# A change to a kernel

A Trainium2 kernel in raw Bass. Each change is traced through the code before it is run; then its result is given, and at the end why.

## The inputs

From the reference program:

~~~python
D_MODEL = 1024
BATCH = 1
SEQ = 128
DEPTH = 2
DEC_BATCH = 1
DEC_SEQ = 256
PAST_LEN = 128
GRID_W = 64
N_MIXERS = 2
N_RWKV_LAYERS = (DEPTH + 1) // 2
N_NA_LAYERS = DEPTH // 2
HEAD_DIM = 64
N_HEADS = D_MODEL // HEAD_DIM
DECAY_LORA = 64
ICLR_LORA = 64
GATE_LORA = 128
WIN_ROWS = 8
WIN_COLS = 16
N_GROUPS = 4
EXPERTS_PER_GROUP = 4
N_EXPERTS = N_GROUPS * EXPERTS_PER_GROUP
TOP_K_IN_GROUP = 2
D_EXPERT = 256
N_MOD = 6
NORM_EPS = 1e-6
GN_EPS = 64e-5
ATTN_BLOCK = 128
kernel_name = 'bidir_rwkv7_natten_hmoe_step'
~~~

The reference program's inputs, by name, type and shape:

~~~text
x_prompt: float32 [1, 128, 1024]
x_sample: float32 [1, 256, 1024]
c: float32 [1, 1024]
state_rwkv: float32 [1, 1, 2, 16, 64, 64]
cache_na_k: float32 [1, 1, 128, 16, 64]
cache_na_v: float32 [1, 1, 128, 16, 64]
c_ctx: float32 [1024]
norm_mix: float32 [2, 1024]
norm_ffn: float32 [2, 1024]
ada_w: float32 [2, 1024, 6144]
ada_b: float32 [2, 6144]
rwkv_mu: float32 [1, 6, 1024]
rwkv_w_r: float32 [1, 1024, 1024]
rwkv_w_k: float32 [1, 1024, 1024]
rwkv_w_v: float32 [1, 1024, 1024]
rwkv_w_o: float32 [1, 1024, 1024]
rwkv_w0: float32 [1, 2, 1024]
rwkv_w1: float32 [1, 2, 1024, 64]
rwkv_w2: float32 [1, 2, 64, 1024]
rwkv_a0: float32 [1, 2, 1024]
rwkv_a1: float32 [1, 2, 1024, 64]
rwkv_a2: float32 [1, 2, 64, 1024]
rwkv_g1: float32 [1, 1024, 128]
rwkv_g2: float32 [1, 128, 1024]
rwkv_k_k: float32 [1, 1024]
rwkv_k_a: float32 [1, 1024]
rwkv_r_k: float32 [1, 16, 64]
rwkv_lnx_g: float32 [1, 1024]
rwkv_lnx_b: float32 [1, 1024]
na_w_qkv: float32 [1, 1024, 3072]
na_w_o: float32 [1, 1024, 1024]
na_rpb: float32 [1, 16, 15, 31]
moe_w_grp: float32 [2, 1024, 4]
moe_b_grp: float32 [2, 4]
moe_w_exp: float32 [2, 1024, 16]
moe_b_exp: float32 [2, 16]
moe_w1: float32 [2, 16, 1024, 256]
moe_w3: float32 [2, 16, 1024, 256]
moe_w2: float32 [2, 16, 256, 1024]
final_norm: float32 [1024]
~~~

## The kernel

This version passes the check below. Parts that the changes do not touch are left out, as marked.

~~~python
from contextlib import ExitStack
import numpy as np
import concourse.bass as bass
from concourse import mybir
F32 = mybir.dt.float32
BF16 = mybir.dt.bfloat16
I32 = mybir.dt.int32
ALU = mybir.AluOpType
ACT = mybir.ActivationFunctionType
AX = mybir.AxisListType
P = 128
D = 1024
DC = D // P
CTX, LAT = 128, 256
# ... lines 15 to 40 left out
S_Y, S_PF, S_PB, S_AF, S_AB, S_R, S_K, S_V, S_NKK = range(9)
NSLAB = 9
def constants():
# ... lines 44 to 66 left out
    for i, l in enumerate(LEVELS):
        m = 1 << l
        for d in range(2):
            early = [n for n in range(P) if (n // m) % 2 == d]
            for j, n in enumerate(early):
# ... lines 72 to 88 left out
    out["c_count"] = np.concatenate([np.tile(s, (P, 1)), s[:, None] + P * np.arange(2 * NT) + 1,
                                     np.tile(BT * np.arange(1.0, THRESHOLDS + 1), (P, 1)),
                                     np.tile([float(b) for pair in PAIR for b in pair] + [-1.0], (P, 1))], 1)
    return {k: np.ascontiguousarray(v, dtype=np.float32) for k, v in out.items()}
class Kernel:
    def __init__(self, nc, a, ctx):
# ... lines 95 to 102 left out
        self.ws = sb("ws", [P, 2 * 4864])
# ... lines 104 to 122 left out
        self.ones16 = self.slab[:, S_NKK, 0:88].bitcast(BF16)
        spare = self.slab[:, S_K:S_NKK + 1, DC * T:SLAB].bitcast(I32)
# ... lines 125 to 128 left out
        self.side = [self.slab[:, i, D:D + PIECE] for i in (S_PB, S_AF, S_K, S_V, S_NKK, S_PF)]
# ... lines 130 to 148 left out
    def act3(self, s):
        return self.slab[:, s, 0:DC * T].rearrange("p (c t) -> p c t", c=DC)
# ... lines 151 to 156 left out
def add_pieces(k):
# ... lines 158 to 182 left out
    def experts(layer):
        return [block_piece(n, layer, b) for s, pair in enumerate(PAIR) if s != SIDE
                for n in ("moe_w1", "moe_w3", "moe_w2") for b in pair if b < NE]
# ... lines 186 to 196 left out
    slot, before = n % NS, n - NS
# ... lines 198 to 219 left out
def phase_inputs(k):
# ... lines 221 to 226 left out
    x3 = k.act3(S_Y)
# ... lines 228 to 297 left out
class Norm:
    ACT_PART, POOL_PART, DVE_PART = (0, 2, 4, 6), (1, 3, 5), (7,)
    SQ = 5000
    def __init__(self, k, name, x_slab, h_slab, tmp_slab, v_gain, mod_at, banks):
# ... lines 302 to 305 left out
        self.x, self.h, self.tmp = k.act3(x_slab), k.act3(h_slab), k.act3(tmp_slab)
# ... lines 307 to 357 left out
    def shift_act(self, act, part):
        act.wait_ge(self.gained, 1)
        for c in part:
# ... lines 361 to 364 left out
    def shift_on(self, eng, ops, part):
        eng.wait_ge(self.gained, 1)
        for c in part:
# ... lines 368 to 376 left out
def phase_ada(k):
# ... lines 378 to 383 left out
    norm = Norm(k, "mix0", S_Y, S_PF, S_NKK, V_NMIX, 0, (2, 3))
    squares = k.act3(S_AF)
# ... lines 386 to 440 left out
def phase_rwkv_project(k):
# ... lines 442 to 447 left out
    h, both = k.act3(S_PF), k.act3(S_PB)
    MU = [0, 1, 4, 5, 2, 3]
    mix = [k.act3(i) for i in (S_AF, S_AB, S_Y, S_AF, S_AB, S_AF)]
    FREE = [0, 0, 0, 8, 9, 11]
    r3, k3, v3 = k.act3(S_R), k.act3(S_K), k.tok3(S_V)
    t1, t2 = k.ws[:, RATES_T:RATES_T + T], k.ws[:, RATES_T + T:RATES_T + 2 * T]
    lora_in = k.sem("lora_in")
    zeros, zero_ok, zero_out = k.slab[:, S_NKK, 0:512], k.sem("zero_ok"), k.sem("zero_out")
# ... lines 456 to 594 left out
ADA = [(0, j) for j in range(4, 12)] + [(1, j) for j in range(12)]
ADA_SLOTS = (5, 0, 1, 2)
def load_ada(k, eng, i):
    n, half = divmod(i, 2)
    layer, j = ADA[n]
    src = k.a["ada_w"][layer].rearrange("(c p) n -> p c n", p=P)[:, 4 * half:4 * half + 4, 512 * j:512 * j + 512]
    eng.dma_start(k.ring[:, ADA_SLOTS[i % 4], :].rearrange("p (c n) -> p c n", c=4), src).then_inc(k.ada_in[i % 4], 16)
def phase_scan(k):
    nc = k.nc
    WORDS = 4864
    k.taken += 1 + NS
    def pair(name):
        return [k.sem(f"scan_{name}{d}") for d in range(2)]
    exp_ar, exp_kb, exp_rest, staged, rate_ok, first_ok, tmp_ok, rest_ok = (pair(n) for n in ("exp_ar", "exp_kb", "exp_rest", "staged", "rate_ok", "first_ok", "tmp_ok", "rest_ok"))
    a_done, a_ok, t_done, t_ok, x_done, x_ok, xt_done, xt_ok = (
        pair(n) for n in ("a_done", "a_ok", "t_done", "t_ok", "x_done", "x_ok", "xt_done", "xt_ok"))
    r_done, r_ok, u_done, u_ok, y_done, y_ok = (pair(n) for n in ("r_done", "r_ok", "u_done", "u_ok", "y_done", "y_ok"))
    half_done, half_ok, late_done, u_all = (pair(n) for n in ("half_done", "half_ok", "late_done", "u_all"))
    khat_ok, kt_done, kt_ok, s_done, s_copied, s_out, s_step, s_ok = (
        pair(n) for n in ("khat_ok", "kt_done", "kt_ok", "s_done", "s_copied", "s_out", "s_step", "s_ok"))
    band_ok, band_out, x_in = (pair(n) for n in ("band_ok", "band_out", "x_in"))
    small_in, solved, z_ok, z_out = (k.sem("scan_" + n) for n in ("small_in", "solved", "z_ok", "z_out"))
    LV = len(LEVELS)
    TILE = [(0, 0), (1, 2), (2, 1)]
    SPREAD = [(c, e) for c in range(2) for e in range(2)]
    def at(step, q, per, local):
        return q * per + (4 * per * step + local)
    ROUNDS = [(step, q) for step in range(3) for q in range(4)]
    LAST = ROUNDS[-1]
    def place(r, d):
        return ROUNDS[r][1], TILE[ROUNDS[r][0]][d], r % 2
    ada_mul, ada_ok, sel_done, sel_ok, mod_ok = (k.sem("scan_" + n) for n in ("ada_mul", "ada_ok", "sel_done", "sel_ok", "mod_ok"))
    MOD_PAIRS = len(ADA) // 2
    z_done, z_read, scanned, mid_ok, centred = (pair(n) for n in ("z_done", "z_read", "scanned", "mid_ok", "centred"))
    kk_scaled, kk_ready, kk_squared, kk_summed, kk_floored, kk_rooted, kk_inverse, cast_done, nkk_ok, state_turned, state_ok, edges_ok, edge_zero = (
# ... lines 630 to 635 stand in the diff
    rate_in = [k.ws[:, RATES_T + T * i:RATES_T + T * i + T] for i in range(2)]
    lora = k.slab[:, S_Y, 0:2 * D]
    reset = k.ws[:, RESET:RESET + NT * (P + 1)]
    norm2, norm, inverse = (k.ws[:, NORMS + 48 * i:NORMS + 48 * i + 48] for i in range(3))
    mid = [k.ws[:, MIDS + 24 * d:MIDS + 24 * d + 24] for d in range(2)]
    state = [k.ws[0:HD, at:at + D] for at in STATE]
    k3, kk, sq = k.act3(S_K), k.act3(S_NKK), k.act3(S_AF)
    sums = k.psum[:, 1, T:T + 48]
    def z_bank(d, i):
        return k.psum[:, 4 * d + 3 * (i % 2), 0:T]
    def norms_of(v, b):
        return v[:, 6 * BATCH[b][0]:6 * BATCH[b][1]]
    class Dir:
        def __init__(self, d):
            w = k.ws[:, WORDS * d:WORDS * (d + 1)]
            lent = k.ring[:, 3 + d, :]
            self.ars, self.kbs = [], []
            for x in (w, lent):
                self.ars.append(x[:, 0:512].rearrange("p (c g t) -> p c g t", c=2, g=2))
                self.kbs.append(x[:, 512:1024].rearrange("p (g c t) -> p g c t", g=2, c=2))
            self.tmp = lent[:, 1024:1280].rearrange("p (c t) -> p c t", c=2)
            self.rate = lent[:, 1280:1536].rearrange("p (c t) -> p c t", c=2)
            self.s = self.s_ctx = lent[:, 1536:1664].rearrange("p (c n) -> p c n", c=2)
            self.s0 = lent[:, 1664:1792].rearrange("p (c n) -> p c n", c=2)
            self.square = lent[0:64, 1792:2048].rearrange("p (i j) -> p i j", i=16)
            self.ak = w[:, 1024:2048].rearrange("p (e c g t) -> p e c g t", e=2, c=2, g=2)
            self.ab = w[:, 2048:3072].rearrange("p (e c g t) -> p e c g t", e=2, c=2, g=2)
            self.x = w[:, 3072:3584].rearrange("p (u t) -> p u t", u=4)
            self.kt = w[:, 3072:3584].rearrange("p (g c f) -> p g c f", g=2, c=2)
            self.xt = w[:, 3584:4096].rearrange("p (u t) -> p u t", u=4)
            self.t1 = w[:, 4096:4352].rearrange("p (u n) -> p u n", u=4)
            self.r = self.t1
            self.u = w[:, 4352:4608].rearrange("p (u n) -> p u n", u=4)
            self.band = lent[:, 1280:1536].rearrange("p (u n) -> p u n", u=4)
            self.v = w[:, 4608:4864].rearrange("p (c e n) -> p c e n", c=2, e=2)
            self.rows = w[:, 4096:4608]
            self.p = k.p4((S_PF, S_PB)[d])
            self.a = k.act3((S_AF, S_AB)[d])
# ... lines 674 to 676 left out
            self.late = slice(64, 128) if d == 0 else slice(0, 64)
            self.early = slice(0, 64) if d == 0 else slice(64, 128)
            spots = k.a["bands"][d].rearrange("(u n) -> u n", u=4)
# ... lines 680 to 684 left out
    D2 = [Dir(0), Dir(1)]
# ... lines 686 to 689 left out
    band_blocks = (k.a["bands"].rearrange("d (b n) -> (d b) n", n=1040)[:, 0:1024]
                   .rearrange("b (i n) -> b i n", i=16)[:, :, 0:16])
    @k.block()
    def _(block):
        @block.tensor
        def _(pe):
# ... lines 696 to 711 left out
            def bands(r, part):
                odd = r % 2
                if part:
                    pe.wait_ge(band_half, r + 1)
                for d, b in enumerate(D2):
                    if part == 0:
                        pe.wait_ge(first_ok[d], 2 * r + 2)
                    for c in range(2):
                        for e in range(2):
                            h = (e + part) % 2
                            rows, toks = slice(64 * e, 64 * e + 64), slice(64 * h, 64 * h + 64)
                            sides = (b.ars[odd][rows, c, 0, toks], b.kbs[odd][rows, 1, c, toks])
                            at = 256 * d + 64 * (2 * e + c)
                            last = nc.tensor.matmul(k.psum[toks, 6, at:at + 64], sides[d], sides[1 - d], start=True, stop=True)
                last.then_inc((band_half, band_done)[part], 1)
            def modulate(m):
                for n in (2 * m, 2 * m + 1):
                    to_rows = slice(2, 34) if n % 2 == 0 else slice(0, 32)
                    for half in range(2):
                        i = 2 * n + half
                        pe.wait_ge(k.ada_in[i % 4], 16 * (i // 4 + 1))
                        w = k.ring[:, ADA_SLOTS[i % 4], :].rearrange("p (c n) -> p c n", c=4)
                        for c in range(4):
                            last = nc.tensor.matmul(k.psum[32 * c:32 * c + 32, 2, :], k.silu_c[:, 4 * half + c, to_rows], w[:, c, :],
                                                    start=i % 4 == 0, stop=i % 4 == 3)
                        last.then_inc(ada_mul, 1)
# ... lines 738 to 743 left out
            def rates_in(lo, hi):
                for i in range(lo, hi):
                    kind, c = Z[i]
                    if i >= 2:
                        for d in range(2):
                            pe.wait_ge(z_read[d], i - 1)
                    for d in range(2):
                        rows = slice(HD * d, HD * d + HD)
                        nc.tensor.matmul(z_bank(d, i), lora[rows, D * kind + c * P:D * kind + c * P + P], rate_in[kind][rows, :],
                                         start=True, stop=True).then_inc(z_done[d], 1)
            def sum_squares(lo, hi):
                for c in range(lo, hi):
                    pe.wait_ge(kk_squared, c + 1)
                    for n in range(NT):
                        last = nc.tensor.matmul(sums[:, 6 * c + 2 * n:6 * c + 2 * n + 2], sq[:, c, P * n:P * n + P], k.headsum[:, H - 2:H],
                                                start=True, stop=True)
                    last.then_inc(kk_summed, 1)
            def casts(lo, hi):
                for c in range(lo, hi):
                    if c >= 2:
                        pe.wait_ge(nkk_ok, c - 1)
                    for n in range(NT):
                        for e in range(2):
                            at = 6 * c + 2 * n + e
                            last = nc.tensor.matmul(k.psum[HD * e:HD * e + HD, (1, 5)[c % 2], P * n:P * n + P],
                                                    inverse[:, at:at + 1].to_broadcast([P, HD]), k.ident[:], start=True, stop=True)
                    last.then_inc(cast_done, 1)
            rates_in(0, 2)
            sum_squares(0, 2)
            rates_in(2, 6)
            pe.wait_ge(kk_floored, 1)
            sum_squares(2, 4)
            pe.wait_ge(kk_inverse, 1)
            casts(0, 2)
            for part in range(2):
                bands(0, part)
            pe.wait_ge(nkk_ok, 1)
            sum_squares(4, 7)
# ... lines 782 to 788 stand in the diff
            casts(4, 6)
            rates_in(14, 16)
            casts(6, DC)
            for d in range(2):
                pe.wait_ge(z_read[d], len(Z))
# ... lines 794 to 803 stand in the diff
                r = 4 * step + q
                for d, b in enumerate(D2):
                    pe.wait_ge(rest_ok[d], 2 * r + 2)
                    pe.wait_ge(y_ok[d], 2 * r + 2)
                    if 1 <= r <= 4:
                        pe.wait_ge(s_copied[d], r)
# ... lines 810 to 815 stand in the diff
                    if r == 0:
                        pe.wait_ge(state_ok, d + 1)
                    if d == 1:
                        for n in range(2):
                            pe.wait_ge(band_ok[n], min(r + 2, len(ROUNDS)))
                    pairs(b, odd, 0, a_done[d])
                for i, l in enumerate(LEVELS):
                    for d, b in enumerate(D2):
                        if i == 0:
                            pe.wait_ge(x_in[d], 32 * r + 32)
                            pe.wait_ge(a_ok[d], 4 * r + 2)
                        else:
                            pe.wait_ge(x_ok[d], LV * r + i)
                        for u in range(4):
                            last = nc.tensor.matmul(k.psum[:, b.bank, 64 * u:64 * u + 64], b.ab[:, u // 2, u % 2, 0, :],
                                                    b.halves(b.x[:, u:u + 1, :], l)[:, 0, :, d, :], start=True, stop=True)
                        last.then_inc(t_done[d], 1)
                    for d, b in enumerate(D2):
                        pe.wait_ge(t_ok[d], LV * r + i + 1)
                        if i:
                            pe.wait_ge(xt_ok[d], LV * r + i)
                        for u in range(4):
                            last = nc.tensor.matmul(k.psum[:, b.bank + 1, 64 * u:64 * u + 64], b.xt[:, u, :], b.t1[:, u, :],
                                                    start=True, stop=True)
                        last.then_inc(x_done[d], 1)
                    turn_x(r, i)
                if step < 2:
                    for d, b in enumerate(D2):
                        pe.wait_ge(khat_ok[d], 2 * r + 2)
                        for g in range(2):
                            for c in range(2):
                                last = nc.tensor.transpose(k.psum[:, b.bank + 3, P * (2 * g + c):P * (2 * g + c) + P],
                                                           b.kbs[odd][:, g, c, :], k.ident[:])
                        last.then_inc(kt_done[d], 1)
                for d in range(2):
                    pe.wait_ge(staged[d], 2 * r + 2)
# ... lines 852 to 858 left out
                for d, b in enumerate(D2):
                    for c, e in SPREAD:
                        last = nc.tensor.matmul(k.psum[:, b.bank + e, 64 * c:64 * c + 64], b.ak[:, e, c, 0, :], b.v[:, c, e, :],
# ... lines 862 to 869 left out
                def y_values(d):
# ... lines 871 to 873 left out
                    for c, e in SPREAD:
                        rows = slice(64 * e, 64 * e + 64)
                        nc.tensor.matmul(k.psum[rows, b.bank + 3 * e, P * c:P * c + P], b.v[:, c, e, :], b.ak[:, e, c, 1, :],
# ... lines 877 to 886 left out
                for u in range(4):
                    for d, b in enumerate(D2):
                        last = nc.tensor.matmul(k.psum[b.late, b.bank + 1, 64 * u:64 * u + 64], b.ab[b.early, u // 2, u % 2, 0, b.late],
                                                b.u[b.early, u, :], start=True, stop=True)
# ... lines 891 to 897 left out
                for u in range(4):
                    for d, b in enumerate(D2):
                        last = nc.tensor.matmul(k.psum[b.late, b.bank + 2, 256 + 64 * u:256 + 64 * u + 64], b.xt[b.late, u, b.late],
                                                b.r[b.late, u, :], start=True, stop=True)
# ... lines 902 to 916 left out
                if r + 2 < len(ROUNDS):
                    bands(r + 2, 0)
                for d, b in enumerate(D2):
                    for c, e in SPREAD:
                        rows = slice(64 * e, 64 * e + 64)
                        out = k.psum[rows, b.bank + 3 * e, P * c:P * c + P]
                        last = nc.tensor.matmul(out, b.u[:, 2 * e + c, :], b.ab[:, e, c, 1, :], start=False, stop=c == 1)
                    last.then_inc(y_done[d], 1)
                if r + 2 < len(ROUNDS):
                    bands(r + 2, 1)
                if r + 1 < MOD_PAIRS:
                    modulate(r + 1)
        @block.scalar
        def _(act):
            def exps(d, q, n, odd, which):
                b = D2[d]
                inc, exc = (b.p[:, bass.ds(2 * q, 2), bass.ds(n, 1), lo:lo + P].squeeze(2) for lo in (1, 0))
# ... lines 934 to 938 left out
            def band_copy(r):
                act.wait_ge(band_done, r + 1)
                for d, b in enumerate(D2):
                    nc.scalar.copy(b.band.rearrange("p u n -> p (u n)"), k.psum[:, 6, 256 * d:256 * d + 256]).then_inc(band_ok[d], 1)
            def rows_copy(m):
                act.wait_ge(ada_mul, 4 * m + 4)
                nc.scalar.copy(D2[0].rows, k.psum[:, 2, :]).then_inc(ada_ok, 1)
            def mod_copy(m):
                layer, j = ADA[2 * m]
                act.wait_ge(sel_done, m + 1)
                nc.scalar.copy(k.mod[:, 48 * layer + 4 * j:48 * layer + 4 * j + 8, :].rearrange("p (b t) s -> p b t s", b=2),
                               k.psum[:, 2, 0:16].rearrange("p (t b s) -> p b t s", t=4, b=2)).then_inc(sel_ok, 1)
            def sigmoids(lo, hi):
                for i in range(lo, hi):
                    kind, c = Z[i]
                    for d, b in enumerate(D2):
                        act.wait_ge(z_done[d], i + 1)
                        if kind == 0:
                            nc.scalar.activation(b.p[:, c, :, 1:P + 1], z_bank(d, i).rearrange("p (n t) -> p n t", n=NT), ACT.Sigmoid,
                                                 bias=k.vec[:, V_W0 + 8 * d + c:V_W0 + 8 * d + c + 1]).then_inc(z_read[d], 1)
                        else:
                            nc.scalar.activation(b.a[:, c, :], z_bank(d, i), ACT.Sigmoid,
                                                 bias=k.vec[:, V_A0 + 8 * d + c:V_A0 + 8 * d + c + 1]).then_inc(z_read[d], 1)
            def roots(b):
                act.wait_ge(kk_floored, b + 1)
                nc.scalar.activation(norms_of(norm, b), norms_of(norm2, b), ACT.Sqrt).then_inc(kk_rooted, 1)
            sigmoids(0, 4)
            roots(0)
            for d in range(2):
                act.wait_ge(centred[d], 1)
                exps(d, *place(0, d), (0, 2))
            for d in range(2):
                exps(d, *place(0, d), (1,))
            sigmoids(4, 5)
            band_copy(0)
# ... lines 974 to 980 stand in the diff
                nc.scalar.activation(k.epe[:, d, :, :], b.p[:, :, :, P], ACT.Exp, scale=-DECAY).then_inc(edges_ok, 1)
# ... lines 982 to 987 stand in the diff
                r = 4 * step + q
                if (step, q) != LAST:
                    for d in range(2):
                        if r:
                            act.wait_ge(y_done[d], r)
                        exps(d, *place(r + 1, d), (1,))
                if r < MOD_PAIRS:
                    if r:
                        rows_copy(r)
                    mod_copy(r)
                for i, l in enumerate(LEVELS):
                    for d, b in enumerate(D2):
                        act.wait_ge(xt_done[d], LV * r + i + 1)
                        nc.scalar.copy(b.halves(b.xt, l)[:, :, :, 1 - d, :],
                                       b.halves(k.psum[:, b.bank + 2, :].rearrange("p (u t) -> p u t", u=4), l)[:, :, :, 1 - d, :]).then_inc(xt_ok[d], 1)
                if step < 2:
                    for d, b in enumerate(D2):
                        act.wait_ge(kt_done[d], r + 1)
                        nc.scalar.copy(b.kt.rearrange("p g c f -> p (g c f)"), k.psum[:, b.bank + 3, :]).then_inc(kt_ok[d], 1)
                for d, b in enumerate(D2):
                    act.wait_ge(r_done[d], r + 1)
                    nc.scalar.copy(b.r.rearrange("p (e c) n -> p e (c n)", e=2), k.psum[:, b.bank:b.bank + 2, 0:P]).then_inc(r_ok[d], 1)
                    if r + 2 < len(ROUNDS):
                        exps(d, *place(r + 2, d), (0,))
                for d, b in enumerate(D2):
                    act.wait_ge(u_done[d], r + 1)
                    nc.scalar.copy(b.u.rearrange("p u n -> p (u n)"), k.psum[:, b.bank + 2, 0:256]).then_inc(u_ok[d], 1)
                    if r + 2 < len(ROUNDS):
                        exps(d, *place(r + 2, d), (2,))
                if step == 0:
                    for d, b in enumerate(D2):
                        act.wait_ge(s_done[d], r + 1)
                        if q:
                            act.wait_ge(s_out[d], 32 * q)
                        nc.scalar.copy(b.s_ctx.rearrange("p c n -> p (c n)"), k.psum[:, b.bank + 1, 0:P]).then_inc(s_copied[d], 1)
                if r + 2 < len(ROUNDS):
                    band_copy(r + 2)
        @block.vector
        def _(dve):
            def scaled_ar(d, r):
                q, n, odd = place(r, d)
                ar = D2[d].ars[odd]
                nkk = k.act3(S_NKK)[:, bass.ds(2 * q, 2), bass.ds(P * n, P)]
                dve.wait_ge(exp_ar[d], r + 1)
                nc.vector.tensor_tensor(ar[:, :, 0, :], ar[:, :, 0, :], nkk, ALU.mult).then_inc(first_ok[d], 1)
            def scaled_kb(d, r):
# ... lines 1034 to 1040 stand in the diff
                ar, kb = b.ars[odd], b.kbs[odd]
                toks = bass.ds(P * n, P)
                res, key = (k.act3(i)[:, bass.ds(2 * q, 2), toks] for i in (S_R, S_K))
                dve.wait_ge(exp_rest[d], r + 1)
                nc.vector.tensor_tensor(ar[:, :, 1, :], ar[:, :, 1, :], res, ALU.mult).then_inc(rest_ok[d], 1)
                for c in range(2):
                    nc.vector.tensor_scalar(b.tmp[:, c, :], b.a[:, bass.ds(2 * q + c, 1), toks].squeeze(1),
                                            k.vec[:, bass.ds(2 * q + (V_KA + c), 1)], k.omka[:, bass.ds(2 * q + c, 1)],
                                            ALU.mult, ALU.add).then_inc(tmp_ok[d], 1)
                dve.wait_ge(tmp_ok[d], 3 * r + 2)
                nc.vector.tensor_tensor(b.tmp, b.tmp, key, ALU.mult).then_inc(tmp_ok[d], 1)
                dve.wait_ge(tmp_ok[d], 3 * r + 3)
                dve.wait_ge(first_ok[d], 2 * r + 2)
                nc.vector.tensor_tensor(kb[:, 0, :, :], kb[:, 0, :, :], b.tmp, ALU.mult).then_inc(rest_ok[d], 1)
            def masked(r, d, i):
                b = D2[d]
                dve.wait_ge(a_done[d], 2 * r + i + 1)
                src = k.psum[:, b.bank + 2 * i:b.bank + 2 * i + 2, :].rearrange("p e (c g t) -> p (e c) g t", c=2, g=2)
                dst = (b.ab, b.ak)[i].rearrange("p e c g t -> p (e c) g t")
                for part, cols in ((slice(0, P), b.late), (b.early, b.early)):
                    mask = k.causal[part, d, :, cols].unsqueeze(1).to_broadcast([part.stop - part.start, 4, 2, 64])
                    nc.vector.tensor_tensor(dst[part, :, :, cols], src[part, :, :, cols], mask, ALU.mult).then_inc(a_ok[d], 1)
            def scans(lo, hi):
                for c in range(lo, hi):
                    for d in range(2):
                        p = k.slab[:, (S_PF, S_PB)[d], :].rearrange("p (c t) -> p c t", c=DC)
                        dve.wait_ge(z_read[d], Z.index((0, c)) + 1)
                        nc.vector.tensor_tensor_scan(p[:, c, :], reset, p[:, c, :], 0.0, ALU.mult, ALU.add).then_inc(scanned[d], 1)
            def centre(b, ways=(0, 1)):
                lo, hi = (NT * c for c in CENTRES[b])
                for d in ways:
                    p = k.slab[:, (S_PF, S_PB)[d], :].rearrange("p (n t) -> p n t", t=P + 1)[:, lo:hi, :]
                    dve.wait_ge(scanned[d], CENTRES[b][1])
                    nc.vector.tensor_copy(mid[d][:, lo:hi], p[:, :, P // 2]).then_inc(mid_ok[d], 1)
                for d in ways:
                    p = k.slab[:, (S_PF, S_PB)[d], :].rearrange("p (n t) -> p n t", t=P + 1)[:, lo:hi, :]
                    dve.wait_ge(mid_ok[d], b + 1)
                    nc.vector.tensor_tensor(p, p, mid[d][:, lo:hi].unsqueeze(2).to_broadcast([P, hi - lo, P + 1]), ALU.subtract).then_inc(centred[d], 1)
            def floor(b):
                dve.wait_ge(kk_summed, BATCH[b][1])
                nc.vector.tensor_scalar(norms_of(norm2, b), norms_of(sums, b), 1e-24, None, ALU.max).then_inc(kk_floored, 1)
            def invert(b):
                dve.wait_ge(kk_rooted, b + 1)
                nc.vector.reciprocal(norms_of(inverse, b), norms_of(norm, b)).then_inc(kk_inverse, 1)
            def divide(lo, hi):
                for c in range(lo, hi):
                    dve.wait_ge(cast_done, c + 1)
                    nc.vector.scalar_tensor_tensor(kk[:, c, :], kk[:, c, :], -1.0, k.psum[:, (1, 5)[c % 2], 0:T],
                                                   ALU.mult, ALU.mult).then_inc(nkk_ok, 1)
            for b in D2:
                nc.vector.memset(b.p[:, :, :, 0:1], 0.0).then_inc(edge_zero, 1)
            for c in range(*BATCH[0]):
                nc.vector.tensor_scalar(kk[:, c, :], k3[:, c, :], k.vec[:, V_KK + c:V_KK + c + 1], None, ALU.mult).then_inc(kk_scaled, 1)
            dve.wait_ge(edge_zero, 2)
            scans(0, 1)
            floor(0)
            scans(1, 2)
            centre(0)
            invert(0)
            divide(0, 2)
            dve.wait_ge(nkk_ok, 2)
            for d in range(2):
                scaled_ar(d, 0)
                scaled_kb(d, 0)
            for d in range(2):
                scaled_rest(d, *place(0, d), 0)
            scans(2, 4)
            centre(1)
            floor(1)
            scans(4, 6)
            invert(1)
            scans(6, DC)
            divide(2, 4)
            centre(2, (0,))
# ... lines 1115 to 1132 stand in the diff
                more = (step, q) != LAST
                masked(r, 0, 0)
                masked(r, 1, 0)
                masked(r, 0, 1)
                for i, l in enumerate(LEVELS):
                    for d, b in enumerate(D2):
                        dve.wait_ge(t_done[d], LV * r + i + 1)
                        src = k.psum[:, b.bank, 0:256].rearrange("p (u b m) -> p u b m", u=4, m=1 << l)
                        mask = k.level[:, d, i, :].rearrange("p (b m) -> p b m", m=1 << l)
                        nc.vector.tensor_tensor(b.t1.rearrange("p u (b m) -> p u b m", m=1 << l), src,
                                                mask.unsqueeze(1).to_broadcast([P, 4, 64 >> l, 1 << l]), ALU.mult).then_inc(t_ok[d], 1)
                    if i == 0:
                        masked(r, 1, 1)
                    for d, b in enumerate(D2):
                        early = b.halves(b.x, l)[:, :, :, d, :]
                        dve.wait_ge(x_done[d], LV * r + i + 1)
                        src = k.psum[:, b.bank + 1, 0:256].rearrange("p (u b m) -> p u b m", u=4, m=1 << l)
                        nc.vector.tensor_tensor(early, early, src, ALU.add).then_inc(x_ok[d], 1)
                    if more:
                        scaled_rest(i, *place(r + 1, i), r + 1)
                ahead = r + 2 < len(ROUNDS)
                if ahead:
                    scaled_ar(0, r + 2)
                    scaled_ar(1, r + 2)
                    scaled_kb(0, r + 2)
                for d, b in enumerate(D2):
                    dve.wait_ge(half_done[d], r + 1)
                    nc.vector.tensor_copy(b.r[b.late].rearrange("p u n -> p (u n)"), k.psum[b.late, b.bank + 1, 0:256]).then_inc(half_ok[d], 1)
                if ahead:
                    scaled_kb(1, r + 2)
                for d, b in enumerate(D2):
                    dve.wait_ge(late_done[d], r + 1)
                    late = b.u[b.late].rearrange("p u n -> p (u n)")
                    nc.vector.tensor_tensor(late, late, k.psum[b.late, b.bank + 2, 256:512], ALU.add).then_inc(u_all[d], 1)
                if step == 1:
                    for d, b in enumerate(D2):
                        n, nxt = TILE[1][d], TILE[2][d]
                        w_end, w_mid = (w[:, bass.ds(2 * q, 2), i:i + 1].to_broadcast([P, 2, 64])
# ... lines 1171 to 1178 left out
                        nc.vector.tensor_tensor(k.s0t[:, d, bass.ds(2 * q, 2), :], b.s, w_mid, ALU.mult).then_inc(s_ok[d], 1)
                for d, b in enumerate(D2):
                    n = TILE[step][d]
                    dve.wait_ge(y_done[d], r + 1)
                    if step == 0 and d == 1:
                        dve.wait_ge(y_ok[0], 2 * r + 4)
                    for e in range(2):
                        rows = slice(64 * e, 64 * e + 64)
                        y = k.act3(S_Y)[rows, bass.ds(2 * q, 2), P * n:P * n + P]
                        src = k.psum[rows, b.bank + 3 * e, 0:256].rearrange("p (c t) -> p c t", c=2)
                        if step == 1 or (step, d) == (0, 0):
                            nc.vector.tensor_copy(y, src).then_inc(y_ok[d], 1)
                        else:
                            nc.vector.tensor_tensor(y, y, src, ALU.add).then_inc(y_ok[d], 1)
            dve.wait_ge(sel_ok, MOD_PAIRS)
            late = k.mod[:, 16:96, :]
            bias = k.vec[:, V_ADAB + 16:V_ADAB + 96].unsqueeze(2).to_broadcast([P, 80, 2])
            nc.vector.tensor_tensor(late, late, bias, ALU.add).then_inc(mod_ok, 1)
        @block.gpsimd
        def _(pool):
            def rates(d, r):
                b, (q, n, _) = D2[d], place(r, d)
                toks = bass.ds(P * n, P)
                nc.gpsimd.tensor_tensor(b.rate, k.act3(S_NKK)[:, bass.ds(2 * q, 2), toks], b.a[:, bass.ds(2 * q, 2), toks],
                                        ALU.mult).then_inc(rate_ok[d], 1)
# ... lines 1204 to 1206 left out
                    n = 15 - j
                    done = SOLVE * r + 2 * (j - 1)
                    if j > 1:
                        pool.wait_ge(solved, done)
                    scratch = k.scratch[:, 0:n * j].rearrange("p (n j) -> p n j", n=n)
                    nc.gpsimd.tensor_tensor(scratch, small[:, j + 1:16, j:j + 1].to_broadcast([64, n, j]),
                                            small[:, j:j + 1, 0:j].to_broadcast([64, n, j]), ALU.mult).then_inc(solved, 1)
                    pool.wait_ge(solved, done + 1)
                    nc.gpsimd.tensor_tensor(small[:, j + 1:16, 0:j], small[:, j + 1:16, 0:j], scratch,
                                            ALU.add).then_inc(solved, 1)
                pool.wait_ge(solved, SOLVE * r + 28)
                if r:
                    pool.wait_ge(z_out, 32 * r)
                lower = k.lower[:].rearrange("p (i j) -> p i j", i=16)
                nc.gpsimd.tensor_tensor(solution, small, lower, ALU.mult).then_inc(solved, 1)
                nc.gpsimd.tensor_tensor(solution_t, small.rearrange("p i j -> p j i"), lower.rearrange("p i j -> p j i"),
                                        ALU.mult).then_inc(solved, 1)
                pool.wait_ge(solved, SOLVE * r + 30)
                for x in (solution, solution_t):
                    nc.gpsimd.memset(x.rearrange("p i j -> p (i j)")[:, 0:256:17], 1.0).then_inc(z_ok, 1)
            def squares(lo, hi):
                for c in range(lo, hi):
                    if c < BATCH[0][1]:
                        pool.wait_ge(kk_scaled, c + 1)
                    else:
                        nc.gpsimd.tensor_scalar(kk[:, c, :], k3[:, c, :], k.vec[:, V_KK + c:V_KK + c + 1], None, ALU.mult).then_inc(kk_ready, 1)
                        pool.wait_ge(kk_ready, c - 1)
                    nc.gpsimd.tensor_tensor(sq[:, c, :], kk[:, c, :], kk[:, c, :], ALU.mult).then_inc(kk_squared, 1)
            squares(0, 5)
            pool.wait_ge(nkk_ok, 2)
            for d in range(2):
                pool.wait_ge(z_read[d], 4)
                rates(d, 0)
            squares(5, DC)
            solve(0)
# ... lines 1242 to 1250 stand in the diff
                r = 4 * step + q
                for d, b in enumerate(D2):
                    n = TILE[step][d]
                    pool.wait_ge(y_ok[d], 2 * r + 2)
                    nc.gpsimd.tensor_copy(b.v.rearrange("p c e n -> p (c e n)"),
                                          k.tok3(S_V)[:, n, bass.ds(256 * q, 256)]).then_inc(staged[d], 1)
                    if step == 2:
                        pool.wait_ge(s_ok[d], 4)
                    nc.gpsimd.tensor_copy(b.s0, k.s0t[:, d, bass.ds(2 * q, 2), :]).then_inc(staged[d], 1)
                if step < 2:
                    for d, b in enumerate(D2):
                        n = TILE[step][d]
                        pool.wait_ge(a_done[d], 2 * r + 2)
                        w_end = b.w_end[:, bass.ds(2 * q, 2), n:n + 1].to_broadcast([P, 2, P])
                        for g in range(2):
                            nc.gpsimd.tensor_tensor(b.kbs[odd][:, g, :, :], b.kbs[odd][:, g, :, :], w_end, ALU.mult).then_inc(khat_ok[d], 1)
                if r + 2 < len(ROUNDS):
                    for d in range(2):
                        pool.wait_ge(first_ok[d], 2 * r + 4)
                        pool.wait_ge(band_out[d], 32 * r + 64)
                        rates(d, r + 2)
                if (step, q) != LAST:
                    solve(r + 1)
        @block.sync
        def _(sp):
            new = k.a["new_state"][0, 0]
            def fetch_small(r):
                for d, b in enumerate(D2):
                    sp.wait_ge(band_ok[d], r + 1)
                    for h in range(2):
                        sp.dma_start(b.band_rows[h], b.band[64 * h:64 * h + 64]).then_inc(band_out[d], 16)
                for d in range(2):
                    sp.wait_ge(band_out[d], 32 * r + 32)
                sp.dma_start(small, band_blocks).then_inc(small_in, 16)
            def store_inverse(r):
# ... lines 1286 to 1330 left out
def phase_rwkv_out(k):
# ... lines 1332 to 1344 left out
    y, sq, tb = k.act3(S_Y), k.act3(S_PF), k.act3(S_PB)
    norm, router_in = Norm(k, "ffn0", S_AB, S_Y, S_PF, V_NFFN, 24, (3, 4)), k.sem("ffn0_router_in")
    af, ab, r3, k3, v3, xt, x = (k.act3(S_AF), k.act3(S_AB), k.act3(S_R), k.act3(S_K), k.tok3(S_V), k.tok3(S_NKK), k.act3(S_AB))
    @k.block()
    def _(block):
# ... lines 1350 to 1424 left out
        def _(pool):
            for g in range(4):
                nc.gpsimd.tensor_tensor(tb[:, 2 * g:2 * g + 2, :], af[:, 2 * g:2 * g + 2, :], ab[:, 2 * g:2 * g + 2, :], ALU.add).then_inc(rates_sum, 1)
# ... lines 1428 to 1505 left out
def phase_router(k, layer, h_slab):
# ... lines 1507 to 1511 left out
    h, rows = k.act3(h_slab), k.tok3(S_R)
# ... lines 1513 to 1691 left out
def phase_moe(k, layer, x_slab, name, v_gain, mod_at):
    nc, a = k.nc, k.a
    first = k.taken
    ringed = [(s, kind, g) for s, pair in enumerate(PAIR) if s != SIDE for kind in range(3) for g, b in enumerate(pair) if b < NE]
# ... lines 1696 to 1706 left out
    x = k.act3(x_slab)
# ... lines 1708 to 1744 left out
    def _(block):
# ... lines 1746 to 1837 left out
        def _(pool):
            def gather(s):
# ... lines 1840 to 1842 left out
                nc.gpsimd.indirect_dma_start(rows[s % 2][0:n, :], None, a["h_rows"],
                                             bass.IndirectOffsetOnAxis(ap=k.block_tokens[0:n, s:s + 1], axis=0),
                                             bounds_check=T - 1, oob_is_err=False).then_inc(gathered[s % 2], 16)
            def put(s):
# ... lines 1847 to 1849 left out
                nc.gpsimd.indirect_dma_start(a["y_rows"], bass.IndirectOffsetOnAxis(ap=k.block_rows[0:n, s:s + 1], axis=0),
                                             ys[s % 2][0:n, :], None, bounds_check=2 * T - 1, oob_is_err=False).then_inc(y_out[s % 2], 16)
            def overflow(s, kinds):
                for kind in kinds:
# ... lines 1854 to 1857 left out
                    nc.gpsimd.indirect_dma_start(k.side[i], None, table,
                                                 bass.IndirectOffsetOnAxis(ap=k.overflow_rows[:, j:j + 1], axis=0),
# ... lines 1860 to 1957 left out
def phase_qkv(k):
# ... lines 1959 to 1966 left out
    h, q3, k3, v3 = k.act3(S_Y), k.act3(S_PF), k.act3(S_PB), k.tok3(S_V)
# ... lines 1968 to 1973 left out
    k_tok, v_tok = k.slab[:, S_NKK, 0:D], k.slab[:, S_NKK, D:2 * D]
    kc = k.slab[:, S_NKK, 2 * D:3 * D].rearrange("p (c t) -> p c t", c=DC)
# ... lines 1976 to 1978 left out
    def _(block):
# ... lines 1980 to 2016 left out
        def _(act):
# ... lines 2018 to 2023 left out
            for half in range(2):
                for e in range(6):
                    row = e + 5 - half
                    src = bass.AP(tensor=a["scratch"].tensor, offset=row * P, ap=[[1, GRID], [15 * P, H], [1, GRID]])
# ... lines 2028 to 2040 left out
        def _(dve):
# ... lines 2042 to 2046 left out
            for g in range(4):
                part = bias[:, 4 * g:4 * g + 4].rearrange("p h e n -> p (h e) n")
                nc.vector.tensor_tensor(part, part, cap.unsqueeze(1).to_broadcast([P, 24, GRID]), ALU.min).then_inc(capped, 1)
            dve.wait_ge(kc_done, 1)
            nc.vector.tensor_copy(kc.rearrange("p c t -> p (c t)").rearrange("p (b n) -> p b n", b=2), k.psum[:, 6:8, :]).then_inc(kc_ok, 1)
def phase_attention(k):
# ... lines 2053 to 2055 left out
    q3, k3, v3, ot = k.act3(S_PF), k.act3(S_PB), k.tok3(S_V), k.act3(S_Y)
    slabs = k.slab[:, S_R:S_K + 1, :].rearrange("p s n -> p (s n)")
    bias = slabs[:, 0:H * 6 * GRID].rearrange("p (h n) -> p h n", h=H)
    v_ctx = k.slab[:, S_NKK, D:2 * D]
    kc = k.slab[:, S_NKK, 2 * D:3 * D].rearrange("p (c t) -> p c t", c=DC)
# ... lines 2061 to 2083 left out
    def _(block):
        @block.tensor
        def _(pe):
            def scores(c, t):
                if c:
                    pe.wait_ge(e_ok, EXPS * (c - 1) + (6, EXPS)[t])
                toks = slice(CTX + P * t, CTX + P * t + P)
                for lo, keys in ((0, k3[:, c, CTX:T]), (LAT, kc[:, c, :])):
                    for e in range(2):
                        rows = slice(64 * e, 64 * e + 64)
                        last = nc.tensor.matmul(score_bank(e, t)[:, lo:lo + keys.shape[-1]], q3[rows, c, toks], keys[rows, :],
# ... lines 2095 to 2234 left out
def phase_na_out(k):
# ... lines 2236 to 2239 left out
    ot, x = k.act3(S_Y), k.act3(S_AB)
# ... lines 2241 to 2289 left out
def phase_store(k, y_slab, out_slab):
    nc = k.nc
    turned, read_out, stored = (k.sem("store_" + n) for n in ("turned", "read", "stored"))
    y, out = k.act3(y_slab), k.tok3(out_slab)
# ... lines 2294 to 2343 left out
def kernel(**inputs):
# ... lines 2345 to 2357 left out
    a["bands"] = nc.dram_tensor("bands", (2, 4 * 8320), F32, kind="Internal").ap()
# ... lines 2359 to 2363 left out
~~~

## The check

Each version is built for the chip and then run in the instruction-level simulator with its race detector on. The run must end, and the outputs must be finite and agree with the reference within bounds. A version can fail by a data race, a semaphore race, a deadlock, NaN or inf, wrong values, a read of memory that it has not written, or a refusal by the build. The simulator fills memory that was never written with NaN and refuses most reads of bytes that still belong to an earlier tile.

## Change 1, to the kernel above

~~~diff
--- before.py
+++ after.py
@@ -630,6 +630,7 @@
         k.sem("scan_" + n) for n in ("kk_scaled", "kk_ready", "kk_squared", "kk_summed", "kk_floored", "kk_rooted", "kk_inverse", "cast_done",
                                      "nkk_ok", "state_turned", "state_ok", "edges_ok", "edge_zero"))
     band_half, band_done = k.sem("scan_band_half"), k.sem("scan_band_done")
+    rate_late = pair("rate_late")
     BATCH = [(0, 2), (2, DC)]
     CENTRES = [(0, 2), (2, 4), (4, DC)]
     Z = [(kind, c) for lo, hi in BATCH for kind in range(2) for c in range(lo, hi)]
@@ -782,7 +783,6 @@
             rates_in(6, 8)
             sum_squares(7, DC)
             rates_in(8, 12)
-            modulate(0)
             pe.wait_ge(kk_inverse, 2)
             casts(2, 4)
             rates_in(12, 14)
@@ -794,10 +794,7 @@
                 for c in range(DC):
                     last = nc.tensor.transpose(k.psum[:, 4 * d + 3, HD * c:HD * c + HD], state[d][:, c * P:c * P + P], k.ident[0:HD, 0:HD])
             last.then_inc(state_turned, 1)
-            for d in range(2):
-                pe.wait_ge(band_ok[d], 1)
-            for part in range(2):
-                bands(1, part)
+            modulate(0)
             pe.wait_ge(nkk_ok, DC)
             for step, q in ROUNDS:
                 odd = q % 2
@@ -810,6 +807,11 @@
                     pairs(b, odd, 1, a_done[d])
                     if d == 0 and r < MOD_PAIRS:
                         select(r)
+                if r == 0:
+                    for d in range(2):
+                        pe.wait_ge(band_ok[d], 1)
+                    for part in range(2):
+                        bands(1, part)
                 for d, b in enumerate(D2):
                     if d == 0 and r < MOD_PAIRS:
                         pe.wait_ge(sel_ok, r + 1)
@@ -974,7 +976,6 @@
             sigmoids(5, 10)
             roots(1)
             sigmoids(10, 16)
-            rows_copy(0)
             for d, b in enumerate(D2):
                 act.wait_ge(centred[d], 3)
                 nc.scalar.activation(k.ep0[:, d, :, :], b.p[:, :, :, 0], ACT.Exp, scale=DECAY).then_inc(edges_ok, 1)
@@ -982,6 +983,7 @@
             for d in range(2):
                 act.wait_ge(centred[d], 2)
                 exps(d, *place(1, d), (0, 2))
+            rows_copy(0)
             band_copy(1)
             for step, q in ROUNDS:
                 odd = q % 2
@@ -1034,7 +1036,10 @@
                 b = D2[d]
                 kb = b.kbs[r % 2]
                 dve.wait_ge(exp_kb[d], r + 1)
-                dve.wait_ge(rate_ok[d], r + 1)
+                if r == 1:
+                    dve.wait_ge(rate_late[d], 1)
+                else:
+                    dve.wait_ge(rate_ok[d], max(r, 1))
                 nc.vector.scalar_tensor_tensor(kb[:, 1, :, :], b.rate, -1.0, kb[:, 0, :, :], ALU.mult, ALU.mult).then_inc(first_ok[d], 1)
             def scaled_rest(d, q, n, odd, r):
                 b = D2[d]
@@ -1115,18 +1120,26 @@
             divide(4, 6)
             centre(2, (1,))
             divide(6, DC)
-            dve.wait_ge(nkk_ok, DC)
+            dve.wait_ge(state_turned, 1)
             for d in range(2):
-                scaled_ar(d, 1)
-                scaled_kb(d, 1)
-            dve.wait_ge(state_turned, 1)
+                dve.wait_ge(centred[d], 3)
+            for d, b in enumerate(D2):
+                nc.vector.memset(b.ak[b.late, :, :, :, b.early], 0.0).then_inc(y_ok[d], 1)
+                nc.vector.memset(b.ab[b.late, :, :, :, b.early], 0.0).then_inc(y_ok[d], 1)
             dve.wait_ge(edges_ok, 4)
             for d, (e, n) in enumerate(((k.ep0, 1), (k.epe, 2))):
                 nc.vector.tensor_tensor(k.s0t[:, d, :, :], k.psum[:, 4 * d + 3, :].rearrange("p (c i) -> p c i", c=DC),
                                         e[:, d, :, n:n + 1].to_broadcast([P, DC, HD]), ALU.mult).then_inc(state_ok, 1)
+            dve.wait_ge(nkk_ok, DC)
             for d, b in enumerate(D2):
-                nc.vector.memset(b.ak[b.late, :, :, :, b.early], 0.0).then_inc(y_ok[d], 1)
-                nc.vector.memset(b.ab[b.late, :, :, :, b.early], 0.0).then_inc(y_ok[d], 1)
+                q, n, _ = place(1, d)
+                toks = bass.ds(P * n, P)
+                dve.wait_ge(z_read[d], len(Z))
+                dve.wait_ge(band_out[d], 32)
+                nc.vector.tensor_tensor(b.rate, k.act3(S_NKK)[:, bass.ds(2 * q, 2), toks], b.a[:, bass.ds(2 * q, 2), toks],
+                                        ALU.mult).then_inc(rate_late[d], 1)
+                scaled_ar(d, 1)
+                scaled_kb(d, 1)
             for step, q in ROUNDS:
                 odd = q % 2
                 r = 4 * step + q
@@ -1242,9 +1255,6 @@
             pool.wait_ge(nkk_ok, DC)
             for d in range(2):
                 pool.wait_ge(z_read[d], len(Z))
-                pool.wait_ge(first_ok[d], 2)
-                pool.wait_ge(band_out[d], 32)
-                rates(d, 1)
             pool.wait_ge(state_ok, 2)
             for step, q in ROUNDS:
                 odd = q % 2
~~~

### Trace

1. Hunks, in order.
   - H1: adds `rate_late = pair("rate_late")`, two semaphores.
   - H2: PE drops `modulate(0)` (bank 2, `ada_mul`) from between `rates_in(8, 12)` and `casts(2, 4)`.
   - H3: PE drops the `band_ok` waits and `bands(1, part)` after the state transposes; `modulate(0)` stands there.
   - H4: PE issues the waits and `bands(1, part)` (bank 6) inside round 0, between the two `pairs` groups.
   - H5 and H6: ACT moves `rows_copy(0)` (bank 2 to `D2[0].rows`, ws 4096:4608) behind the edge exps and the exps of round 1, before `band_copy(1)`.
   - H7: `scaled_kb` waits `rate_late[d]` for r == 1, else `rate_ok[d]` at `max(r, 1)`.
   - H8: DVE memsets of `ak`/`ab` move ahead of `s0t`, behind `state_turned` and `centred[d]` 3; the round-1 rate product moves to DVE, and `scaled_ar/kb(d, 1)` come last.
   - H9: Pool drops two waits and `rates(d, 1)`.

2. H7, counts. Pool now increments `rate_ok[d]` in `rates(d, 0)` (1), then in `rates(d, r + 2)` at r=0 (2), r=1 (3), up to r=9 (11, for round 11). The wait for round 0 is `max(0,1)` = 1, for round 2 it is 2, for round 3 it is 3, for round 11 it is 11. Each equals the increment carrying that round. Round 1 waits `rate_late[d]` 1, raised only by its own product. The counts close.

3. H8, the DVE product. It reads `k.act3(S_NKK)`, written by Pool and by the DVE `divide`; `dve.wait_ge(nkk_ok, DC)` covers all 8 chunks. It reads `b.a`, written by ACT sigmoids. `Z` has 2·2 + 2·6 = 16 entries, and `z_read[d]` at `len(Z)` = 16 covers them. It writes `b.rate`, lent 1280:1536, the same bytes as `b.band`. Is the DMA of band 0 still reading them? `fetch_small(0)` adds two increments of 16 to each `band_out[d]`, so `dve.wait_ge(band_out[d], 32)` means both reads ended. Full multiples are used, as the Trainium skill requires in its DMA page. ACT's write of band 0 precedes them through `band_ok`, and the round-0 read of rate by `scaled_kb` precedes ACT's write through `first_ok` and `bands(0)`.

4. Read after write on DVE: the Vector page of the Trainium skill warns that the drain does not make this safe. `scaled_kb(d, 1)` waits `rate_late[d]` 1 before reading `b.rate`, so it is ordered. Operands are [P,2,128] fp32 in SBUF, all starting at partition 0, so no quadrant mismatch exists. The next writers of these bytes are ACT `band_copy(1)`, which waits `band_done` 2, reached after `first_ok[d]` 4, and Pool `rates(d, 2)`, which waits `first_ok[d]` 2·0+4 = 4 and `band_out[d]` 64. Both follow the DVE read.

5. H8, early memsets. They clear parts of ws 1024:3072 in each half. The ws holds temporaries at offsets left out (`RATES_T`, `RESET`, `NORMS`, `MIDS`, `STATE`). Taking any overlap as possible, each is tested.
   - `state` is read by PE transposes, closed by `state_turned` 1.
   - `rate_in` is read by `rates_in(14, 16)` at the latest, earlier on PE; matmuls complete in program order, so `state_turned` covers it.
   - `inverse` is read by `casts(6, DC)`, also before the transposes, so it is covered although `nkk_ok` is not yet awaited there. `divide` reads `kk` and PSUM, not ws.
   - `norm` and `norm2`: ACT's roots ended at `kk_rooted` 2, awaited by `invert(1)`, and `invert(1)` ended before PE passed `kk_inverse` 2.
   - `reset` is read by scans; `centre(2, …)` awaits `scanned[d]` 8.
   - `mid` is read by the subtraction that raises `centred[d]`, which is awaited at 3. Three centres per direction give exactly 3.
   All temporaries are dead before the clears.

6. `y_ok[d]` still reaches 2 from two memsets, but earlier than `state_ok` and `first_ok` 4. Who leaned on it? PE in round 0 waits `y_ok[d]` 2 and `rest_ok[d]` 2, then computes the first pairs from the round-0 buffers, after `pe.wait_ge(nkk_ok, DC)`. That wait protects cast banks 1 and 5 from the new writes. The second `pairs` keeps `state_ok` d+1, protecting the state banks 3 and 7. Pool passes `state_ok` 2 before its copy of `k.s0t`, then `y_ok`. Every printed user has its own wait. SP waits in the omitted lines cannot be read; if one uses `y_ok`, that value still follows the end of all temporaries in step 5.

7. H3 and H4, PSUM. `modulate(0)` writes bank 2, where no state transpose, z bank (0, 3, 4, 7), cast bank (1, 5) or band bank (6) lies. `bands(1)` overwrites bank 6 after `band_ok[d]` 1, when ACT has copied band 0. `b.bank` and the body of `pairs` are left out. From `masked`, the first pair group is read at `b.bank` and `b.bank + 1` and the second at `b.bank + 2` and `+ 3`; with the state tiles at 4d+3, this fits bank = 4d. Then the first groups use 0, 1, 4, 5, and bank 6 is needed only by the second group of d=1, behind `band_ok[n]` at min(0+2, 12) = 2. That holds until ACT has copied band 1.

8. Deadlock: could PE, ACT and DVE wait in a ring?
   - PE `modulate(0)` needs ada loads 0 to 3 and raises `ada_mul` to 4.
   - ACT runs edges (`centred` 3), exps for round 1 (`centred` 2), then `rows_copy(0)` (`ada_mul` 4). The printed part shows no need for `select`.
   - DVE needs `state_turned`, `edges_ok` 4, and `exp_ar/exp_kb` 2, all raised before ACT's `rows_copy(0)`; also `band_out` 32 from SP after band 0.
   - PE round 0 passes `rest_ok`, `y_ok`; `select(0)` needs the rows copy, which is ahead of `band_copy(1)` on ACT. Then `bands(1)` needs `first_ok` 4 from DVE.
   - ACT `band_copy(1)` gets `band_done` 2, then `mod_copy(0)` with `sel_done` 1 already issued. PE then waits `sel_ok` 1.
   Had `bands(1)` stood after the `sel_ok` wait, ACT would be stuck at `band_copy(1)`; it stands before it, so the ring is open. `bands(1)` also needs no `x_in`, so `fetch_small(1)` can run whichever way SP orders it.

9. H5/H6, rows. `D2[0].rows` shares bytes with `t1` and `u`. Round-0 `t1` is written by DVE after `t_done` 1, behind `select(0)` on PE; `u` later still. Bank 2 is read by `rows_copy(0)` before `select` writes it, which the code does through `ada_ok` (the body of `select` is omitted and unchanged). Ws 4096:4608 is not in the memset range.

10. H9, Pool waits removed. `first_ok[d]` 2 and `band_out[d]` 32 guarded only the removed rate write. The following accesses, `b.v` and `b.s0`, stand behind `state_ok` 2 and `y_ok` 2. `state_ok` is raised on DVE before the new band wait, so Pool does not wait on itself. Its `solve(0)` precedes all this.

11. H1: two more semaphores. The printed names of this phase come to roughly 110; the total with the other phases cannot be formed, as `k.sem` is omitted.

12. Weighing: the riskiest new access is the DVE write to `b.rate` over `b.band`, closed by `dve.wait_ge(band_out[d], 32)` before and `rate_late[d]` after. Second is the early memset over the ws temporaries, closed by `state_turned` together with `centred[d]` 3. The new queue order has no ring in the printed lines. Remaining doubt lies in omitted SP, `exps` and `select` lines. The forecast is a pass.

Verdict before the run: it passes the check (chance of passing: 86 in 100).

### Result

The version passed the check. It also gave the right result on a Trainium2 chip.

## Why change 1 passed

A near version failed with a data race:

~~~text
RaceCondition: Single-core race (core 0)
WRITE(ws) without proper synchronization with prior op READ(ws) which is DVE instruction #141, but this WRITE is only synchronized with DVE instructions through #140.
Prior Instruction I-4368 : DVE TensorTensor wait:S[scan_mid_ok1]>=3 out=[dt.float32@slab_set+7740:[[27864, 128], [1, 1548]]] in=[dt.float32@slab_set+7740:[[27864, 128], [1, 1548]], dt.float32@ws_set+6468:[[9728, 128], [1, 12], [0, 129]]] op=AluOpType.subtract  update:S[scan_centred1]++1
Current Instruction I-4376 : DVE Memset out=[dt.float32@ws_set+5952:[[9728, 64], [128, 8], [1, 64]]] mode=Const constant=0  update:S[scan_y_ok1]++1
~~~

From that version to this one:

~~~diff
--- before.py
+++ after.py
@@ -1122,4 +1122,6 @@
             divide(6, DC)
             dve.wait_ge(state_turned, 1)
+            for d in range(2):
+                dve.wait_ge(centred[d], 3)
             for d, b in enumerate(D2):
                 nc.vector.memset(b.ak[b.late, :, :, :, b.early], 0.0).then_inc(y_ok[d], 1)
~~~

The easiest place to break is the early clear of `b.ak` and `b.ab`, whose bytes still hold temporaries. The memset in the message starts at ws 5952, which is 4864 + 1024 + 64. Its block 4 covers 6464 to 6527, so it covers the 12 floats at 6468 that `centre(2, (1,))` reads as `mid[1]`.

`dve.wait_ge(state_turned, 1)` does not cover that read. On PE the transposes follow `casts(6, DC)`, whose last trip waits `nkk_ok` 6, reached by `divide(4, 6)`. DVE issues that before the subtract. No printed PE wait ahead of the transposes needs the subtract.

The near version adds no wait that needs the subtract, and its message agrees: the memset is synchronized only through DVE #140, while the subtract is #141. The added `dve.wait_ge(centred[d], 3)` waits for the increment the subtract itself carries, `scan_centred1`. Three centres per direction make 3 exact.

Before the change, `dve.wait_ge(edges_ok, 4)` stood ahead of the memsets, and ACT raises it only after its own `centred[d]` 3.

The deciding rule comes from the message: issue order on DVE does not order a write after an earlier read. The Trainium skill measures only read-after-write there. On the chip this version gave the right result; no chip result is given for the near version.

The trace in hindsight. The forecast was right. Step 5 decided it: it listed the temporaries under the clears and closed `mid` with `centred[d]` at 3, the wait the near version lacks. The recounts hold: 11 `rate_ok` increments, 16 entries in `Z`, `ada_mul` 4, and about 110 semaphores named in the phase. Steps 6, 7, 8 and 9 leaned on left-out bodies (SP waits, `pairs`, `exps`, `select`), and step 11 on `k.sem`. The pass settles these for the simulator, including the absence of a ring and enough semaphores; the chip result is one correct run.

To carry over. When a DVE clear moves ahead of a wait that carried order indirectly (here `edges_ok`), find for each temporary under it the last reader, on the same engine too, and check that a remaining wait covers that reader.
